# A change to a kernel

A Trainium2 kernel in Tile for eight cores. Each change is traced through the code before it is run; then its result is given, and at the end why.

## The inputs

From the reference program:

~~~python
D_MODEL = 2048
BATCH = 1
SEQ = 256
DEPTH = 2
N_META = 16
EPS = 1e-6
ATT_HEADS = 8
QK_NOPE = 128
QK_ROPE = 64
V_DIM = 128
Q_LORA = 512
KV_LORA = 256
ROPE_THETA = 10000.0
Q_BLOCK = 128
ATT_WIDTH = ATT_HEADS * V_DIM
SSM_GROUP = 16
SSM_WIDTH = D_MODEL - ATT_WIDTH
SSM_GROUPS = SSM_WIDTH // SSM_GROUP
SSM_STATE = 64
DT_MIN = 1e-3
DT_MAX = 1e-1
MIX_WIDTH = ATT_WIDTH + SSM_WIDTH
IN_COLS = Q_LORA + KV_LORA + QK_ROPE + SSM_WIDTH
D_FF = 5632
N_EXPERTS = 8
TOP_K = 2
D_FF_EXPERT = 1408
N_DENSE = (DEPTH + 1) // 2
N_MOE = DEPTH // 2
kernel_name = "hybrid_mla_s5_moe_encoder"
F32 = jnp.float32
~~~

The reference program's inputs, by name, type and shape, before any split over the cores:

~~~text
x: bfloat16 [1, 256, 2048]
meta_tokens: bfloat16 [16, 2048]
mix_norm: bfloat16 [2, 2048]
w_in: bfloat16 [2, 2048, 1856]
q_norm: bfloat16 [2, 512]
w_uq: bfloat16 [2, 512, 1536]
kv_norm: bfloat16 [2, 256]
w_ukv: bfloat16 [2, 256, 2048]
ssm_lambda_re: bfloat16 [2, 2, 64, 64]
ssm_lambda_im: bfloat16 [2, 2, 64, 64]
ssm_log_step: bfloat16 [2, 2, 64]
ssm_b_re: bfloat16 [2, 2, 64, 64, 16]
ssm_b_im: bfloat16 [2, 2, 64, 64, 16]
ssm_c_re: bfloat16 [2, 2, 64, 16, 64]
ssm_c_im: bfloat16 [2, 2, 64, 16, 64]
ssm_d: bfloat16 [2, 1024]
ssm_w_glu: bfloat16 [2, 1024, 1024]
attn_out_norm: bfloat16 [2, 1024]
ssm_out_norm: bfloat16 [2, 1024]
w_out: bfloat16 [2, 2048, 2048]
ffn_norm: bfloat16 [2, 2048]
dense_w_gate: bfloat16 [1, 2048, 5632]
dense_w_up: bfloat16 [1, 2048, 5632]
dense_w_down: bfloat16 [1, 5632, 2048]
moe_router: bfloat16 [1, 2048, 8]
moe_w_gate: bfloat16 [1, 8, 2048, 1408]
moe_w_up: bfloat16 [1, 8, 2048, 1408]
moe_w_down: bfloat16 [1, 8, 1408, 2048]
final_norm: bfloat16 [2048]
~~~

## The kernel

This version passes the check below. Parts that the changes do not touch are left out, as marked.

~~~python
import math
import numpy as np
from concourse import mybir
import concourse.bass as bass
F16 = mybir.dt.float16
BF = mybir.dt.bfloat16
F32 = mybir.dt.float32
U16 = mybir.dt.uint16
ALU = mybir.AluOpType
AF = mybir.ActivationFunctionType
AX = mybir.AxisListType
L = 272
META = 16
EPS = 1e-6
G8 = [list(range(8))]
R1, R2, R3, S, P = 0, 45056, 90112, 114688, 136960
MAGIC = 12582912.0
TWO_PI = 6.283185
def input_shard_spec():
    c8 = ("core_a", "core_b", "hbm")
    return {
        "w_uq": (None, None, c8),
# ... lines 23 to 43 left out
def _rope_consts():
    inv = 10000.0 ** (-np.arange(0, 64, 2, dtype=np.float64) / 64)
    ang = inv[:, None] * np.arange(L, dtype=np.float64)[None, :]
    c, s = np.cos(ang), np.sin(ang)
    cs = np.concatenate([c, c, s, s], 0)
    cd = np.concatenate([c, c, c, c], 0)
    sd = np.concatenate([s, s, s, s], 0)
    return cs, cd, sd
def kernel(tc, ins, outs):
    nc = tc.nc
    out = outs[0]
    V, A, PE, GP, SP = nc.vector, nc.scalar, nc.tensor, nc.gpsimd, nc.sync
# ... lines 56 to 62 left out
    NT = np.stack([nE, nE, nF, nF]).reshape(1, -1).repeat(128, 0)
    NM = np.stack([nE, nF]).reshape(1, -1).repeat(128, 0)
# ... lines 65 to 70 left out
    c4 = np.concatenate([(kk_[:, None] < kk_[None, :]).astype(np.float16), np.ones((128, 128), np.float16), np.tile(kk_[None, :].astype(np.float16), (128, 1))], 1)
# ... lines 72 to 92 left out
    with tc.manual_schedule(engines={mybir.EngineType.SP, mybir.EngineType.PE, mybir.EngineType.DVE, mybir.EngineType.Activation, mybir.EngineType.Pool}), tc.sbuf_pool(name="main", bufs=1) as pool, tc.psum_pool(name="ps", bufs=8) as pp:
        cnt = [0]
        def T(off, shape, dt, name):
            cnt[0] += 1
            return pool.tile(list(shape), dt, offset=off, name=f"{name}_{cnt[0]}", tag=f"{name}_{cnt[0]}")
        def PS():
            cnt[0] += 1
            return pp.tile([128, 512], F32, name="ps", tag="ps")
        def mm(o, l, r, st, sp):
            PE.matmul(o, lhsT=l, rhs=r, start=st, stop=sp)
        def warm(n):
            if not n:
                return
            wps = PS()
            for _ in range(n):
                mm(wps[:, :], I16[:], I16[:].unsqueeze(1).to_broadcast([128, 4, 128]), True, True)
        def xchg(dst, src, repeat=None, rearrange=None):
            with tc.collective(replica_groups=G8, shared_outs=[dst], sems=1) as cc:
                (recv,) = cc.sems
                inc = cc.remote_dma_broadcast_einops(dst.bitcast(U16), src.bitcast(U16), remote_sem=recv, repeat=repeat, rearrange=rearrange)
                cc.wait_inc(recv, inc, acquire=[dst])
        gdump = nc.dram_tensor("gdump", [16, 4], F16, kind="Internal")
        gcnt = [0]
        def gate(t):
            g = gcnt[0]
            gcnt[0] += 1
            SP.dma_start(out=gdump[g:g + 1, 0:2], in_=t)
        pof = [P + 57184]
        def small(shape, dt, name):
            n = int(np.prod(shape[1:])) * (4 if dt == F32 else 2)
            t = T(pof[0], shape, dt, name)
            pof[0] += (n + 31) // 32 * 32
            assert pof[0] <= 196608 - 512
            return t
# ... lines 127 to 133 left out
        XS = R2 + 28672
# ... lines 135 to 146 left out
        PH = C2[:, 0:4]
        NT4 = C2[:, 4:68].rearrange("p (tj d) -> p tj d", d=2)
        NM2 = C2[:, 68:100].rearrange("p (tj d) -> p tj d", d=2)
        RJ = C2[:, 100:135]
        SGN = C2[:, 135:136]
        HPI = C2[:, 136:137]
        MHALF = C2[:, 137:145]
        ident = C1[:, 0:128]
        CS = C1[:, 128:400]
        C3 = T(P + 1600, [128, 544], F32, "c3")
        COSD, SIND = C3[:, 0:272], C3[:, 272:544]
        ones_t = T(P + 3776, [128, 128], F32, "ones")
        GP.memset(ones_t[:], 1.0)
        ones = ones_t[:]
        I16 = T(P + 4288, [128, 128], F16, "i16")
        IBF = T(P + 4544, [128, 128], BF, "ibf")
# ... lines 163 to 167 left out
        H = T(P + 4800, [128, 2, L], F32, "h")
        smw = {}
        def load_win(l, part):
            w = smw.setdefault(l, {})
            if part == 0:
                w["win"] = T(S, [128, 16, 232], BF, "win")
            wi = ins["w_in"][l].rearrange("(k p) f -> p k f", p=128)
            for h in range(2):
                ks = slice(8 * h, 8 * h + 8)
                if part == 0:
                    SP.dma_start(out=w["win"][:, ks, 0:104], in_=wi[:, ks, bass.ds(pid * 104, 104)])
                else:
                    SP.dma_start(out=w["win"][:, ks, 104:232], in_=wi[:, ks, bass.ds(pid * 128 + 832, 128)])
# ... lines 181 to 193 left out
        def load_glu(l):
            w = smw[l]
            w["wglu"] = T(S + 15616, [128, 8, 128], BF, "wglu")
            SP.dma_start(out=w["wglu"][:], in_=ins["ssm_w_glu"][l].rearrange("(k p) f -> p k f", p=128))
            w["wout"] = T(S + 7424, [128, 16, 256], BF, "wout")
            for h in range(4):
                SP.dma_start(out=w["wout"][:, 4 * h:4 * h + 4, :], in_=ins["w_out"][l, 512 * h:512 * h + 512].rearrange("(k p) f -> p k f", p=128))
        rawb = T(P + 36832, [64, 2, 1024], BF, "rawb")
        rawc = T(R3 + 14848, [64, 16, 2, 64], BF, "rawc")
        def load_raw(i):
            nm = ("ssm_b_re", "ssm_b_im", "ssm_c_re", "ssm_c_im")[i]
            r = slice(32 * (i % 2), 32 * (i % 2) + 32)
            for dup in range(2):
                if i < 2:
                    SP.dma_start(out=rawb[r, dup, :], in_=ins[nm].rearrange("l d g a b -> (l d g) (a b)"))
                else:
                    SP.dma_start(out=rawc[r, :, dup, :], in_=ins[nm].rearrange("l d g a b -> (l d g) a b"))
        gsc = nc.dram_tensor("gsc", [2, 832], BF, kind="Internal")
# ... lines 212 to 223 left out
        def load_w0(k0, k1):
            for k in range(k0, k1):
                ksl = slice(128 * k, 128 * k + 128)
                SP.dma_start(out=W0[k // 8][:, k % 8, 0:704], in_=ins["dense_w_gate"][0, ksl, :])
                SP.dma_start(out=W0[k // 8][:, k % 8, 768:1408], in_=ins["dense_w_up"][0, ksl, 0:640])
        def load_w0_tail():
            for h in range(2):
                SP.dma_start(out=W0[h][:, :, 704:768], in_=ins["dense_w_up"][0, 1024 * h:1024 * h + 1024, 640:704].rearrange("(k p) f -> p k f", p=128))
# ... lines 232 to 237 left out
        def load_prm():
            for l in range(2):
                SP.dma_start(out=prm_b[0:104, l, 0:1], in_=gsc[l, bass.ds(pid * 104, 104)].unsqueeze(1))
        def load_prm2():
            for l in range(2):
                SP.dma_start(out=prm_b[:, l, 1:2], in_=ins["attn_out_norm"][l].unsqueeze(1))
                SP.dma_start(out=prm_b[:, l, 2:3], in_=ins["ssm_out_norm"][l].unsqueeze(1))
                SP.dma_start(out=prm_b[:, l, 3:5], in_=ins["ffn_norm"][l].rearrange("(k p) -> p k", p=128))
                SP.dma_start(out=prm_b[:, l, 5:7], in_=ins["mix_norm"][l, bass.ds(pid * 256, 256)].rearrange("(k p) -> p k", p=128))
                SP.dma_start(out=dtT[:, l, :], in_=ins["ssm_d"][l].rearrange("(g c) -> c g", c=16))
# ... lines 248 to 261 left out
        def load_rest0():
            SP.dma_start(out=xo[0][0:16, :], in_=ins["meta_tokens"][:, bass.ds(pid * 256, 256)])
            SP.dma_start(out=xo[0][16:128, :], in_=ins["x"][0, 0:112, bass.ds(pid * 256, 256)])
            SP.dma_start(out=xo[1][:, :], in_=ins["x"][0, 112:240, bass.ds(pid * 256, 256)])
            SP.dma_start(out=xo[2][0:16, :], in_=ins["x"][0, 240:256, bass.ds(pid * 256, 256)])
            load_glu(0)
            SP.dma_start(out=wr[:], in_=ins["moe_router"][0, bass.ds(pid * 256, 256), :].rearrange("(k p) e -> p k e", p=128))
            SP.dma_start(out=e8[:], in_=d_e8[bass.ds(pid * 128, 128), :])
            load_prm2()
            load_w0(4, 16)
            load_w0_tail()
        lamT = small([128, 2, 32], F32, "lamT")
        RAW = T(R2 + 24576, [128, 4, 16, 32], F16, "RAW")
        dtv = small([128, 32], F32, "dtv")
        def ssm_lam():
            ps = PS()
            V.tensor_copy(lamt[:, :, 1, :], lamt[:, :, 0, :])
            for i in range(2):
                mm(ps[:, 32 * i:32 * i + 32], lamt[:, i].rearrange("r a b -> r (a b)"), IBF[0:32, 0:32], True, True)
            V.tensor_copy(lamT[:].rearrange("p a b -> p (a b)"), ps[:, 0:64])
            A.activation(out=dtv[:], in_=ldt[:], func=AF.Exp)
        def ssm_raw(i):
            for h in range(2):
                ps = PS()
                for c8 in range(8):
                    c = 8 * h + c8
                    if i == 0:
                        src = rawb[:].rearrange("r u (p c) -> r c (u p)", c=16)[:, c, :]
                    else:
                        src = rawc[:, c].rearrange("r u p -> r (u p)")
                    mm(ps[:, 64 * c8:64 * c8 + 64], src, IBF[0:64, 0:64], True, True)
                A.copy(RAW[:, 2 * i:2 * i + 2, 8 * h:8 * h + 8, :], ps[:].rearrange("p (c i r) -> p i c r", c=8, i=2))
        def build_ssm(l, B0, B):
            sl = slice(16 * l, 16 * l + 16)
            n = [0]
            def sm():
                n[0] += 64
                assert n[0] <= 1536
                return T(B0 + n[0] - 64, [128, 16], F32, "bs")
            def tt(o, a, b, op):
                V.tensor_tensor(out=o, in0=a, in1=b, op=op)
            def fl2(t):
                return t.rearrange("p a b -> p (a b)")
            ZA = B0 + 1536
# ... lines 306 to 310 left out
            def nfrac(o, a, t):
                V.tensor_scalar(out=t, in0=a, scalar1=MAGIC, scalar2=None, op0=ALU.add)
                V.scalar_tensor_tensor(out=o, in0=t, scalar=MAGIC, in1=a, op0=ALU.subtract, op1=ALU.subtract)
# ... lines 314 to 344 left out
            COS = T(P + 15776, [128, 16, 35], F32, "COS")
            SIN = T(P + 18016, [128, 16, 35], F32, "SIN")
# ... lines 347 to 360 left out
            SE = GP
            def st(o, a, b, op):
                SE.tensor_tensor(out=o, in0=a, in1=b, op=op)
# ... lines 364 to 377 left out
            def pterm(o, ta, xa):
                tt(o, tT[:, ta].unsqueeze(2).to_broadcast(sh), xa.unsqueeze(1).to_broadcast(sh), ALU.mult)
            EG = T(ZA, [128, 8, 16, 16], F16, "EG")
            tmpb = T(ZA + 4096, [128, 8, 16, 16], F16, "tmpb")
            ET = T(P + 22496, [128, 16, 128], F16, "ET") if l else T(R3 + 14848, [128, 16, 192], F16, "ET")
            Fm = T(P + 26592, [128, 8, 16, 16], F16, "Fm")
            F2 = T(P + 30688, [128, 128, 16], F16, "F2")
            M = T(P + 34784, [128, 8, 128], F16, "M")
# ... lines 386 to 425 left out
            KC = T(ZA, [128, 8, 240], F16, "KC")
# ... lines 427 to 433 left out
            for q in range(4):
                ps = PS()
                for j in range(2):
                    g = 2 * q + j
                    o = ps[0:16, 240 * j:240 * j + 240]
                    PE.matmul(o[:, 112:240], lhsT=Bst[:, :, g], rhs=Ff[:, :, g], start=True, stop=False, skip_group_check=True)
                    PE.matmul(o[:, 0:128], lhsT=Bst[:, :, 8 + g], rhs=Ff[:, :, 8 + g], start=False, stop=True, skip_group_check=True)
                p2 = ps[0:16, 0:480].rearrange("p (j c) -> p j c", j=2)
                kd = KC[0:16, 2 * q:2 * q + 2, 112:128]
                A.copy(KC[0:16, 2 * q:2 * q + 2, :], p2)
                if l:
                    V.tensor_tensor(out=kd, in0=p2[:, :, 112:128], in1=td[:, 2 * q:2 * q + 2, :], op=ALU.add)
                else:
                    GP.tensor_tensor(out=kd, in0=kd, in1=td[:, 2 * q:2 * q + 2, :], op=ALU.add)
            for s in range(8 if l else 0):
                SP.dma_start(out=M[16 * s:16 * s + 16, :, :], in_=KC[0:16, :, (7 - s) * 16:(7 - s) * 16 + 128])
            yield
            for q in range(4):
                ps = PS()
                mm(ps[:, :], SW16[:], Fl[:, 512 * q:512 * q + 512], True, True)
                A.copy(F2l[:, 512 * q:512 * q + 512], ps[:])
            yield
            if l == 0:
                for q in range(4):
                    ps = PS()
                    for s in range(8):
                        mm(ps[:, 0:256].rearrange("p (j c) -> p j c", j=2), Z16[:, 112 - 16 * s:240 - 16 * s], KC[:, 2 * q:2 * q + 2, (7 - s) * 16:(7 - s) * 16 + 128], s == 0, s == 7)
                    A.copy(fl2(M[:, 2 * q:2 * q + 2]), ps[:, 0:256])
            B.update(F=Ff, F2=F2)
            yield
        def rs_tok(ms_src, n, name):
            r = T(misc(n * 4), [128, n], F32, name)
            V.tensor_scalar(out=r[:], in0=ms_src, scalar1=EPS, scalar2=None, op0=ALU.add)
            GP.tensor_tensor(out=r[:], in0=r[:], in1=MHALF[:, 0:n], op=ALU.pow)
            return r
        mof = [0]
        def misc(nbytes):
            nb = (nbytes + 31) // 32 * 32
            if mof[0] + nb > 1024:
                mof[0] = 0
            o = P + 50688 + mof[0]
            mof[0] += nb
            return o
        def rows_of(dst, cols, tts, doff, scale=None):
            diag = T(doff, [128, len(tts), 128], F32, "diag")
            V.tensor_tensor(out=diag[:], in0=ident.unsqueeze(1).to_broadcast([128, len(tts), 128]), in1=cols.unsqueeze(2).to_broadcast([128, len(tts), 128]), op=ALU.mult)
            ps = PS()
            w = tts[-1][1] - tts[0][0]
            for j, (a, b) in enumerate(tts):
                a0 = a - tts[0][0]
                mm(ps[:, a0:a0 + b - a], ones[0:b - a, :], diag[0:b - a, j, 0:b - a], True, True)
            A.copy(dst, ps[:, 0:w])
            return ps
        def part_ss(sqs, col, tts, base):
            ps = PS()
            for j, (a, b) in enumerate(tts):
                for i, s in enumerate(sqs):
                    mm(ps[:, j:j + 1], s[:, a - base:a - base + 128], col, i == 0, i == len(sqs) - 1)
            return ps
        T0 = [(0, 128), (128, 256), (256, 272)]
# ... lines 494 to 497 left out
        B = {}
        bgen = build_ssm(0, R3, B)
        next(bgen)
        XT = T(P + 6976, [128, 16, L], BF, "xt0")
        win0 = smw[0]["win"]
# ... lines 503 to 506 left out
        def xtr(k0, k1):
            for k in range(k0, k1):
                ps = PS()
                for j, (a, b) in enumerate(T0):
                    mm(ps[:, a:b], xt[j][0:b - a, 128 * k:128 * k + 128], IBF[0:b - a, 0:b - a], True, True)
                if k % 2 == 0:
                    V.tensor_copy(XT[:, k, :], ps[:, 0:L])
                else:
                    A.copy(XT[:, k, :], ps[:, 0:L])
        ss0 = small([128, 3], F32, "ss0")
# ... lines 517 to 520 left out
        def ssq(j):
            a, b = T0[j]
            if j == 2:
                A.activation(out=junk[:, 0:256], in_=xq[:], func=AF.Square, scale=2048.0 ** -0.5, accum_out=sq8[:])
                return
            A.activation(out=junk[0:b - a, :], in_=xt[j][0:b - a, :], func=AF.Square, scale=2048.0 ** -0.5, accum_out=ss0[0:b - a, j:j + 1])
        def wfold(h):
            ks = slice(8 * h, 8 * h + 8)
            gbc = lambda n: gm0[:, ks].unsqueeze(2).to_broadcast([128, 8, n])
            GP.tensor_tensor(out=wg32[:, ks], in0=win0[:, ks, 0:104], in1=gbc(104), op=ALU.mult)
            GP.tensor_copy(whi[:, ks], wg32[:, ks])
        def ufold(h):
            ks = slice(8 * h, 8 * h + 8)
            gbc = lambda n: gm0[:, ks].unsqueeze(2).to_broadcast([128, 8, n])
            GP.tensor_tensor(out=wu0[:, ks], in0=win0[:, ks, 104:232], in1=gbc(128), op=ALU.mult)
        def wfold2(h):
            ks = slice(8 * h, 8 * h + 8)
            V.tensor_tensor(out=wlo[:, ks], in0=wg32[:, ks], in1=whi[:, ks], op=ALU.subtract)
        ssq(0)
        ssq(1)
        ssq(2)
        V.tensor_reduce(out=sel8[:], in_=ident.rearrange("p (t c) -> p t c", c=8), axis=AX.X, op=ALU.add)
        ps = PS()
        mm(ps[:, 0:16], gb[:], IBF[0:16, 0:16], True, True)
        V.tensor_copy(gm0[:], ps[:, 0:16])
        xtr(0, 16)
        mC0 = T(P + 51712, [128, 2 * L + 12], F16, "mC")
        GP.memset(mC0[:], 0.0)
        wfold(0)
        wfold(1)
        ps = PS()
        mm(ps[0:16, 0:1], sel8[:], sq8[:], True, True)
        V.tensor_copy(ss0[0:16, 2:3], ps[0:16, 0:1])
        warm(4)
        rh0t = rs_tok(ss0[:], 3, "rh0")
        wfold2(0)
        wfold2(1)
        ufold(0)
        ufold(1)
        def prep0():
            V.tensor_copy(mkb[0:104, :], mkf[0:104, :])
            V.tensor_copy(prm[:, :, 0:1], prm_b[:, :, 0:1])
        def own_h():
            for m in range(2):
                ps = PS()
                for j, (a, b) in enumerate(T0):
                    mm(ps[:, a:b], xo[j][0:b - a, 128 * m:128 * m + 128], IBF[0:b - a, 0:b - a], True, True)
                A.copy(H[:, m, :], ps[:, 0:L])
        def send_A(l, gcol, q0, tts, hsq):
            w = L - q0
            n3 = len(tts)
            mA = T(P + 56064, [128, 2 * w + 2 * n3], F16, "mA")
            if n3 == 3:
                GP.memset(hsq[:, :, L:384], 0.0)
            for g in range(2):
                V.tensor_scalar(out=mA[:, g * w:(g + 1) * w], in0=H[:, g, q0:L], scalar1=prm[:, l, gcol + g:gcol + g + 1], scalar2=None, op0=ALU.mult)
            A.activation(out=hsq[:, :, 0:w], in_=H[:, :, q0:L], func=AF.Square)
            ps = part_ss([hsq[:, 0], hsq[:, 1]], onec[:, 0:1], tts, q0)
            mv = mA[:, 2 * w:].bitcast(F32)
            V.tensor_copy(mv, ps[:, 0:n3])
            XG = T(P + 6976, [128, 8, 2 * w + 2 * n3], F16, "XG")
            xchg(XG[:], mA[:], repeat="R p f -> S p R f")
            warm(10)
            ms = T(misc(12), [128, n3], F32, "msA")
            V.tensor_reduce(out=ms[:], in_=XG[:, :, 2 * w:].bitcast(F32).rearrange("p r c -> p c r"), axis=AX.X, op=ALU.add)
            r = rs_tok(ms[:], n3, "rA")
            return XG, r
        def mixer(l, get_x, rh, B, TA, W, loads, hooks):
            hk = lambda nm: hooks.get(nm, lambda: None)()
            q0 = 0 if l == 0 else META
            nq = L - q0
            tq = T0 if l == 0 else T1
            n3 = len(tq)
            XO = P + 6976
            nh = 1 if l else 2
            CW = nh * L
            psc, psu = PS(), PS()
            cws = [lambda k: W["win"][:, k, 0:104]] if l else [lambda k: whi[:, k, :], lambda k: wlo[:, k, :]]
            uw = (lambda k: W["win"][:, k, 104:232]) if l else (lambda k: wu0[:, k, :])
            Rh = T(TA + 22272, [128, L], F32, "Rh")
            for k in range(16):
# ... lines 602 to 611 left out
            if l:
                mC = T(P + 51712, [128, CW + 12], F16, "mC")
                GP.memset(mC[:], 0.0)
            else:
                mC = mC0
            c32 = T(TA + 13120, [128, L], F32, "c32")
            V.tensor_tensor(out=c32[0:104, :], in0=psc[0:104, 0:L], in1=Rh[0:104, :], op=ALU.mult)
            A.activation(out=sq[0:104, 0:L], in_=c32[0:104, :], func=AF.Square)
            if l:
                V.tensor_scalar(out=mC[0:104, 0:L], in0=c32[0:104, :], scalar1=prm[0:104, l, 0:1], scalar2=None, op0=ALU.mult)
            else:
                cg = T(TA + 20640, [128, L], F32, "cg")
                V.tensor_scalar(out=cg[0:104, :], in0=c32[0:104, :], scalar1=prm[0:104, l, 0:1], scalar2=None, op0=ALU.mult)
                V.tensor_copy(mC[0:104, 0:L], cg[0:104, :])
                V.tensor_tensor(out=mC[0:104, L:2 * L], in0=cg[0:104, :], in1=mC[0:104, 0:L], op=ALU.subtract)
            ps = PS()
            for j, (a, b) in enumerate(T0):
                mm(ps[:, j:j + 1], sq[0:104, a:a + 128], mkb[0:104, 1:2], True, True)
            for j, (a, b) in enumerate(tq):
                mm(ps[:, 3 + j:4 + j], sq[0:104, a:a + 128], mkb[0:104, 0:1], True, True)
            mv = mC[:, CW:].bitcast(F32)
            V.tensor_copy(mv[:, 0:3 + n3], ps[:, 0:3 + n3])
            CG = T(P + 36832, [128, 8, L + 12], F16, "CG") if l else T(R2 + 28672, [128, 8, CW + 12], F16, "CG")
            xchg(CG[:], mC[:], repeat="R p f -> S p R f")
            loads(0, CG[0:1, 0, 0:2])
            for k in range(8, 16):
                mm(psu[:, 0:L], uw(k), get_x(k), False, k == 15)
            hk("postC")
            def ssm():
                u16 = T(TA, [128, L], F16, "u16")
                V.tensor_tensor(out=u16[:], in0=psu[:, 0:L], in1=Rh[:], op=ALU.mult)
                ut = T(TA + 544, [34, 8, 8, 16], F16, "ut")
                for hf in range(2):
# ... lines 645 to 649 left out
                    if hf == 0:
                        V.tensor_copy(dst, srcp)
                    else:
                        A.copy(dst, srcp)
                U = T(TA + 2592, [128, 8, 34], F16, "U")
# ... lines 655 to 657 left out
                V.tensor_copy(U[:].rearrange("p g k -> p (g k)"), ps[:, 0:L])
                yield
                v = T(TA + 5312, [128, 16, 35], F32, "v")
                Gs = T(TA + 7552, [128, 16, 35], F32, "Gs")
# ... lines 662 to 665 left out
                for d in range(2):
                    p1, p2 = PS(), PS()
                    for g in range(8):
                        rhs = U[:, g, :] if d == 0 else U[:, g, ::-1]
                        cl = slice(34 * g, 34 * g + 34)
                        mm(p1[:, cl], B["ET"][:, 8 * d + g, 0:128], rhs, True, True)
                        if l == 0:
                            mm(p2[:, cl], B["ET"][:, 8 * d + g, 64:192], rhs, True, True)
                            continue
                        mm(p2[0:64, cl], B["ET"][:, 8 * d + g, 64:128], rhs, True, True)
                        mm(p2[64:128, cl], B["ET"][:, 8 * d + g, 0:64], rhs, True, True)
                    tA = T(TA + 3136, [128, 8, 34], F32, "tA")
                    tB = T(TA + 4224, [128, 8, 34], F32, "tB")
                    ds = slice(8 * d, 8 * d + 8)
                    V.tensor_tensor(out=tA[:], in0=p1[:, 0:L].rearrange("p (g k) -> p g k", g=8), in1=B["COS"][:, ds, 1:35], op=ALU.mult)
                    V.tensor_tensor(out=tB[:], in0=p2[:, 0:L].rearrange("p (g k) -> p g k", g=8), in1=B["SIN"][:, ds, 1:35], op=ALU.mult)
                    V.tensor_tensor(out=v[:, ds, 1:35], in0=tA[:], in1=tB[:], op=ALU.add)
                    V.tensor_tensor_scan(out=fl(Gs[:, ds]), data0=fl(B["D0"][:, ds]), data1=fl(v[:, ds]), initial=0.0, op0=ALU.mult, op1=ALU.add)
                    for o, tb in ((Hc, "COS"), (Hs, "SIN")):
                        ov_ = o[:, ds, 0:34] if d == 0 else o[:, ds, 33::-1]
                        V.tensor_tensor(out=ov_, in0=Gs[:, ds, 0:34], in1=B[tb][:, ds, 0:34], op=ALU.mult)
                yield
                ysb = T(TA + 544, [34, 8, 8, 16], F16, "ysb")
                for hf in range(2):
                    ps = PS()
                    for j in range(4):
                        g = 4 * hf + j
                        o = ps[0:34, 128 * j:128 * j + 128]
                        for d in range(2):
                            mm(o, Hc[:, 8 * d + g, 0:34], B["F"][:, :, 8 * d + g], d == 0, False)
                            mm(o, Hs[:, 8 * d + g, 0:34], B["F2"][:, :, 8 * d + g], False, False)
                        mm(o, U[:, g, :], B["M"][:, g, :], False, True)
                    dst = ysb[:, :, 4 * hf:4 * hf + 4, :].rearrange("k t g c -> k g t c")
                    srcp = ps[0:34, :].rearrange("k (g t c) -> k g t c", t=8, g=4)
# ... lines 700 to 717 left out
                GG = T(P + 41376, [128, 8, nq], F16, "GG")
                xchg(GG[:], mG[:], repeat="R p f -> S p R f")
                loads(1, GG[0:1, 0, 0:2])
                yield (g2, GG)
            def att():
                V.tensor_scalar(out=W["wq"][:, :, 192:224], in0=W["wq"][:, :, 160:192], scalar1=-1.0, scalar2=None, op0=ALU.mult)
                V.tensor_copy(W["wq"][:, :, 224:256], W["wq"][:, :, 128:160])
                if l == 0:
                    V.tensor_copy(selb[:], self_[:])
                msc = T(misc(24), [128, 6], F32, "msc")
                V.tensor_reduce(out=msc[:], in_=CG[:, :, CW:].bitcast(F32).rearrange("p r c -> p c r"), axis=AX.X, op=ALU.add)
                rc = rs_tok(msc[:], 6, "rc")
                rkv = rc[:, 0:3]
                yield
                Rk = T(TA + 15840, [128, L], F32, "Rk")
                rows_of(Rk[:], rkv, T0, TA + 19104)
                yield
                qn = T(XO, [128, nq], F32, "qn")
                qr = T(XO + 1088, [128, nq], F32, "qr")
                kn = T(XO + 2176, [128, L], F32, "kn")
                kr = T(XO + 3264, [128, L], F32, "kr")
                psk, pa, pb = PS(), PS(), PS()
                for h in range(nh):
                    hs = slice(h * L, h * L + L)
                    for s in range(4):
                        mm(psk[:, 0:L], W["wkv"][:, s, 0:128], CG[:, 4 + s, hs], s + h == 0, s == 3 and h == nh - 1)
                    mm(pa[:, 0:L], selb[:, 0:128], CG[:, 7, hs], h == 0, h == nh - 1)
                    mm(pb[:, 0:L], selb[:, 128:256], CG[:, 7, hs], h == 0, h == nh - 1)
                kt = T(TA + 20640, [128, L], F32, "kt")
                V.tensor_tensor(out=kt[:], in0=pa[:, 0:L], in1=COSD, op=ALU.mult)
                V.tensor_tensor(out=kr[:], in0=pb[:, 0:L], in1=SIND, op=ALU.mult)
                V.tensor_tensor(out=kr[:], in0=kr[:], in1=kt[:], op=ALU.add)
                V.tensor_tensor(out=kn[:], in0=psk[:, 0:L], in1=Rk[:], op=ALU.mult)
                yield
                psq, psr = PS(), PS()
                for o, c0 in ((psr, 128), (psq, 0)):
                    for h in range(nh):
                        for s in range(5):
                            mm(o[:, 0:nq], W["wq"][:, s, c0:c0 + 128], CG[:, s, h * L + q0:h * L + L], s + h == 0, s == 4 and h == nh - 1)
                V.tensor_tensor(out=qr[:], in0=psr[:, 0:nq], in1=CS[:, q0:L], op=ALU.mult)
                A.copy(qn[:], psq[:, 0:nq])
                sc = 192.0 ** -0.5
                srq = T(misc(12), [128, 3], F32, "srq")
                V.tensor_scalar(out=srq[:], in0=rc[:, 3:6], scalar1=sc, scalar2=None, op0=ALU.mult)
                yield
                Vv = T(XO + 4352, [128, 3, 128], F16, "Vv")
                psv = PS()
                for j, (a, b) in enumerate(T0):
                    for s in range(4):
                        mm(psv[0:b - a, 128 * j:128 * j + 128], CG[:, 4 + s, a:b], W["wkv"][:, s, 128:256], s == 0, s == 3)
                for j, (a, b) in enumerate(T0):
                    A.activation(out=Vv[0:b - a, j, :], in_=psv[0:b - a, 128 * j:128 * j + 128], func=AF.Copy, scale=rkv[0:b - a, j:j + 1])
                yield
                Pm = T(XO + 5120, [128, 3, L], F16, "Pm")
                PT = T(XO + 6752, [128, 3, nq], F16, "PT")
                mx = T(misc(12), [128, 3], F32, "mx")
                nb = T(misc(12), [128, 3], F32, "nb")
                sm_ = T(misc(12), [128, 3], F32, "sm")
                dg = T(TA + 19104, [128, 3, 128], F16, "dg")
                psS = []
                for j, (a, b) in enumerate(tq):
                    n = b - a
                    pss = PS()
                    mm(pss[0:n, 0:L], qn[:, a - q0:b - q0], kn[:], True, False)
                    mm(pss[0:n, 0:L], qr[:, a - q0:b - q0], kr[:], False, True)
                    psS.append(pss)
                    V.reduce_max(out=mx[0:n, j:j + 1], in_=pss[0:n, 0:L], axis=AX.X)
                    V.tensor_scalar(out=nb[0:n, j:j + 1], in0=mx[0:n, j:j + 1], scalar1=srq[0:n, j:j + 1], scalar2=-1.0, op0=ALU.mult, op1=ALU.mult)
                    A.activation(out=Pm[0:n, j, :], in_=pss[0:n, 0:L], func=AF.Exp, scale=srq[0:n, j:j + 1], bias=nb[0:n, j:j + 1], accum_out=sm_[0:n, j:j + 1])
# ... lines 787 to 789 left out
                for j, (a, b) in enumerate(tq):
                    n = b - a
                    V.reciprocal(out=sm_[0:n, j:j + 1], in_=sm_[0:n, j:j + 1])
                    V.tensor_scalar(out=dg[0:n, j, :], in0=ident[0:n, :], scalar1=sm_[0:n, j:j + 1], scalar2=None, op0=ALU.mult)
                    for i, (ka, kb) in enumerate(T0):
                        mm(pst[i][0:kb - ka, a - q0:b - q0], Pm[0:n, j, ka:kb], dg[0:n, j, 0:n], True, True)
                for i, (ka, kb) in enumerate(T0):
                    if i == 1:
                        V.tensor_copy(PT[0:kb - ka, i, :], pst[i][0:kb - ka, 0:nq])
                    else:
                        A.copy(PT[0:kb - ka, i, :], pst[i][0:kb - ka, 0:nq])
                pso = PS()
                for i, (ka, kb) in enumerate(T0):
                    mm(pso[:, 0:nq], Vv[0:kb - ka, i, :], PT[0:kb - ka, i, :], i == 0, i == 2)
                mO = T(P + 53408, [128, nq + 2 * n3], F16, "mO")
                sq2 = T(TA + 21728, [128, 384], BF, "sq2")
                if n3 == 3:
                    GP.memset(sq2[:, nq:], 0.0)
                A.activation(out=sq2[:, 0:nq], in_=pso[:, 0:nq], func=AF.Square)
                V.tensor_scalar(out=mO[:, 0:nq], in0=pso[:, 0:nq], scalar1=prm[:, l, 1:2], scalar2=None, op0=ALU.mult)
                ps = part_ss([sq2[:]], onec[:, 1:2], tq, q0)
                mv = mO[:, nq:].bitcast(F32)
                V.tensor_copy(mv, ps[:, 0:n3])
                OG = T(P + 36832, [128, 8, nq + 2 * n3], F16, "OG")
                xchg(OG[:], mO[:], repeat="R p f -> S p R f")
                yield OG
            gs, ga = ssm(), att()
            next(gs)
            hk("postU")
            next(ga)
            hk("att0")
            next(ga)
            hk("att0b")
            next(ga)
            next(gs)
            hk("rot")
            next(ga)
            hk("att1b")
            next(ga)
            hk("att1")
            g2, GG = next(gs)
            next(ga)
            OG = next(ga)
            def glu():
# ... lines 834 to 839 left out
                V.scalar_tensor_tensor(out=g2[:], in0=th[:], scalar=1.0, in1=g2[:], op0=ALU.add, op1=ALU.mult)
                mS = T(P + 52832, [128, nq + 2 * n3], F16, "mS")
                sq3 = T(TA + 14208, [128, 384], BF, "sq3")
                if n3 == 3:
                    GP.memset(sq3[:, nq:], 0.0)
                A.activation(out=sq3[:, 0:nq], in_=g2[:], func=AF.Square, scale=0.25)
                V.tensor_scalar(out=mS[:, 0:nq], in0=g2[:], scalar1=prm[:, l, 2:3], scalar2=0.25, op0=ALU.mult, op1=ALU.mult)
                ps = part_ss([sq3[:]], onec[:, 1:2], tq, q0)
                mv = mS[:, nq:].bitcast(F32)
                V.tensor_copy(mv, ps[:, 0:n3])
                SG = T(P + 45728, [128, 8, nq + 2 * n3], F16, "SG")
                xchg(SG[:], mS[:], repeat="R p f -> S p R f")
                return SG
            SG = glu()
            def omm(pw, buf, kb0, m):
                for k in range(8):
                    mm(pw[m][:, 0:nq], W["wout"][:, kb0 + k, 128 * m:128 * m + 128], buf[:, k, 0:nq], k == 0, k == 7)
            def oadd(pw, R, m):
                t = T(TA + 3136 + 1088 * m, [128, nq], F32, "wo")
                V.tensor_tensor(out=t[:], in0=pw[m][:, 0:nq], in1=R[:], op=ALU.mult)
                V.tensor_tensor(out=H[:, m, q0:L], in0=H[:, m, q0:L], in1=t[:], op=ALU.add)
            po, pz = [PS(), PS()], [PS(), PS()]
            def orow_r(buf):
                ms = T(misc(12), [128, n3], F32, "ms")
                V.tensor_reduce(out=ms[:], in_=buf[:, :, nq:].bitcast(F32).rearrange("p r c -> p c r"), axis=AX.X, op=ALU.add)
                return rs_tok(ms[:], n3, "rs")
            def orow_R(r, ro):
                R = T(ro, [128, nq], F32, "R")
                rows_of(R[:], r[:], tq, TA + 19104)
                return R
# ... lines 870 to 872 left out
            RO = orow_R(rO, TA + 16928)
# ... lines 874 to 879 left out
            RS = orow_R(rS, TA + 18016)
            oadd(pz, RS, 0)
            oadd(pz, RS, 1)
        def glu_hid(pg, pu, R, R05, n, hid_out, i, base, rows=128):
            a = T(base, [128, n], F32, "ga")
            b = T(base + 1088, [128, n], F32, "gb")
            t = T(base + 2176 + 1088 * (i % 2), [128, n], F32, "gt")
            V.tensor_tensor(out=a[0:rows], in0=pg, in1=R[0:rows], op=ALU.mult)
            V.tensor_tensor(out=b[0:rows], in0=pu, in1=R05[0:rows], op=ALU.mult)
            A.activation(out=t[0:rows], in_=a[0:rows], func=AF.Tanh, scale=0.5)
            V.scalar_tensor_tensor(out=t[0:rows], in0=t[0:rows], scalar=1.0, in1=a[0:rows], op0=ALU.add, op1=ALU.mult)
            V.tensor_tensor(out=hid_out, in0=t[0:rows], in1=b[0:rows], op=ALU.mult)
        def loads0(step, t):
            if step == 0:
                gate(t)
                load_rest0()
        def rows0():
            prep0()
            next(bgen)
            next(bgen)
        def postC0():
            ssm_raw(0)
        def postU0():
            ssm_raw(1)
            next(bgen)
            next(bgen)
        def nx():
            next(bgen)
        def nxx():
            next(bgen)
            next(bgen)
        def nx2():
            next(bgen)
            next(bgen)
            warm(4)
            next(bgen)
        def att1():
            for _ in bgen:
                pass
            A.activation(out=sq8[:], in_=sq8[:], func=AF.Exp)
            V.tensor_copy(prm[:, :, 1:8], prm_b[:, :, 1:8])
            own_h()
# ... lines 922 to 925 left out
        DD = T(R3, [128, 6, 2048], BF, "DD")
# ... lines 927 to 935 left out
        MG = [T(R2 + 22528 * i, [128, 8, 1408], BF, "MG") for i in range(2)]
        MU = [T(R1 + 22528 * i, [128, 8, 1408], BF, "MU") for i in range(2)]
        def load_moe(t, nm, k0, k1):
            for k in range(k0, k1):
                SP.dma_start(out=t[k // 8][:, k % 8, :], in_=ins[nm][0, 0, 128 * k:128 * k + 128, :])
        B1 = {}
        bgen = build_ssm(1, R2 + 28672, B1)
        RF = T(P + 49024, [128, L], F32, "RF")
# ... lines 944 to 988 left out
        NQ = 256
# ... lines 990 to 993 left out
        def loads1(step, t):
            gate(t)
            if step == 0:
                load_moe(MU, "moe_w_up", 0, 16)
# ... lines 998 to 1003 left out
        V.tensor_tensor(out=wrg[:], in0=wr[:], in1=prm[:, 1, 3:5].unsqueeze(2).to_broadcast([128, 2, 8]), op=ALU.mult)
# ... lines 1005 to 1029 left out
        for k in range(11):
            t, kk = (MD1, k) if k < 6 else (MD2, k - 6)
            SP.dma_start(out=t[:, kk, :], in_=ins["moe_w_down"][0, 0, 128 * k:128 * k + 128, :])
        qo = [P + 27392]
        def Q(shape, dt, name):
            n = int(np.prod(shape[1:])) * (2 if dt in (F16, BF) else 4)
            t = T(qo[0], shape, dt, name)
            qo[0] += (n + 31) // 32 * 32
            assert qo[0] <= P + 28640
            return t
        lgm = Q([128, 2, 9], F32, "lgm")
        V.tensor_reduce(out=lgm[:].rearrange("p j c -> p (j c)"), in_=XT2[:, :, 512:548].bitcast(F32).rearrange("p r c -> p c r"), axis=AX.X, op=ALU.add)
        rr = rs_tok(lgm[:, :, 8], 2, "rr")
        lg = Q([128, 2, 8], F32, "lg")
        V.tensor_tensor(out=lg[:], in0=lgm[:, :, 0:8], in1=rr[:].unsqueeze(2).to_broadcast([128, 2, 8]), op=ALU.mult)
        m8 = Q([128, 2, 8], F32, "m8")
        for j in range(2):
            V.max(out=m8[:, j, :], in_=lg[:, j, :])
        lo8 = Q([128, 2, 8], F32, "lo8")
        V.tensor_tensor(out=lo8[:], in0=lg[:], in1=e8[:].unsqueeze(1).to_broadcast([128, 2, 8]), op=ALU.mult)
        lo = Q([128, 2], F32, "lo")
        V.tensor_reduce(out=lo[:], in_=lo8[:], axis=AX.X, op=ALU.add)
        mask = Q([128, 2], F32, "mask")
        V.tensor_tensor(out=mask[:], in0=lo[:], in1=m8[:, :, 1], op=ALU.is_ge)
# ... lines 1054 to 1056 left out
        mm(psp[:, 0:1], TRI, mask16[:, 0:1], True, True)
        mm(psp[:, 1:2], TRI, mask16[:, 1:2], True, False)
        mm(psp[:, 1:2], ON16, mask16[:, 0:1], False, True)
        mm(psp[:, 2:3], ON16, mask16[:, 0:1], True, False)
        mm(psp[:, 2:3], ON16, mask16[:, 1:2], False, True)
        mr = Q([128, 2], F32, "mr")
        V.tensor_tensor(out=mr[:], in0=mask[:], in1=rr[:], op=ALU.mult)
        pos = Q([128, 4], F32, "pos")
        V.tensor_copy(pos[:, 0:3], psp[:, 0:3])
        ST = T(P + 19872, [128, 2, 128], F16, "ST")
        SG_ = T(P + 20896, [128, 2, 128], F16, "SGt")
        S2 = T(P + 20384, [128, 2, 128], F16, "S2")
        XA = T(P + 45728, [128, 16, 128], F16, "XA")
        hid = T(P + 24576, [128, 11, 128], F16, "hid1")
        Y = T(P + 15776, [128, 2048], F16, "Y")
# ... lines 1072 to 1077 left out
        ga = Q([128, 2, 2], F32, "ga")
        V.tensor_tensor(out=ga[:, :, 0], in0=m8[:, :, 1], in1=m8[:, :, 0], op=ALU.subtract)
        V.tensor_tensor(out=ga[:, :, 1], in0=lo[:], in1=m8[:, :, 0], op=ALU.subtract)
        A.activation(out=ga[:], in_=ga[:], func=AF.Exp)
        go = Q([128, 2], F32, "go")
        V.tensor_scalar(out=go[:], in0=ga[:, :, 0], scalar1=2.0, scalar2=2.0, op0=ALU.mult, op1=ALU.add)
        V.reciprocal(out=go[:], in_=go[:])
        V.tensor_tensor(out=go[:], in0=go[:], in1=ga[:, :, 1], op=ALU.mult)
        V.tensor_tensor(out=go[:], in0=go[:], in1=mask[:], op=ALU.mult)
        def moe_gather():
            for q in range(4):
                ps = PS()
                for i in range(4):
                    k = 4 * q + i
                    for j in range(2):
                        mm(ps[:, 128 * i:128 * i + 128], XT2[:, k // 2, 256 * j + 128 * (k % 2):256 * j + 128 * (k % 2) + 128], ST[:, j, :], j == 0, j == 1)
                o = XA[:, 4 * q:4 * q + 4, :].rearrange("p a b -> p (a b)")
                if q % 2 == 0:
                    V.tensor_copy(o, ps[:])
                else:
                    A.copy(o, ps[:])
        def moe_s2():
            for j in range(2):
                V.tensor_scalar(out=SG_[:, j, :], in0=IOTA, scalar1=pos[:, j:j + 1], scalar2=go[:, j:j + 1], op0=ALU.is_equal, op1=ALU.mult)
            ps = PS()
            for j in range(2):
                mm(ps[:, 128 * j:128 * j + 128], SG_[:, j, :], I16[:], True, True)
            A.copy(S2[:].rearrange("p j t -> p (j t)"), ps[:, 0:256])
# ... lines 1106 to 1141 left out
        with tc.If(nrt > 128):
# ... lines 1143 to 1146 left out
            moe_s2()
            moe_ffn(False)
        xchg(dst[:], src[:], rearrange="R p S m t -> S p R m t")
        pf = PS()
        for r in range(8):
            mm(pf[:], I16[:], dst[:, r].rearrange("p m t -> p (m t)"), r == 0, False)
        mm(pf[:], I16[:], rdst[:].rearrange("p r g t -> p (r g t)"), False, True)
        gfb = T(P + 15776, [128, 16], BF, "gfb")
        SP.dma_start(out=gfb[:], in_=ins["final_norm"].rearrange("(k p) -> p k", p=128))
        gf = T(P + 15840, [128, 16], F32, "gf")
        V.tensor_copy(gf[:], gfb[:])
        hf = T(P + 15936, [128, 16, 32], F32, "hf")
        V.tensor_tensor(out=hf[:], in0=pf[:].rearrange("p (m t) -> p m t", m=16), in1=gf[:].unsqueeze(2).to_broadcast([128, 16, 32]), op=ALU.mult)
        sqf = T(P + 17984, [128, 16, 32], BF, "sqf")
        A.activation(out=sqf[:].rearrange("p m t -> p (m t)"), in_=pf[:], func=AF.Square)
        psn = PS()
        for q in range(4):
            for m in range(16):
                mm(psn[32 * q:32 * q + 32, 0:1], sqf[:, m, :], onec[:, 0:1], m == 0, m == 15)
        pso = PS()
        for q in range(4):
            for j in range(4):
                mm(pso[32 * q:32 * q + 32, 128 * j:128 * j + 128], hf[:, 4 * q + j, :], ident, True, True)
        msf = T(P + 19008, [128, 1], F32, "msf")
        V.tensor_copy(msf[:], psn[:, 0:1])
        rf = rs_tok(msf[:], 1, "rf")
        mF = T(P + 19072, [128, 512], BF, "mF")
        V.tensor_scalar(out=mF[:], in0=pso[:], scalar1=rf[:, 0:1], scalar2=None, op0=ALU.mult)
        FG = T(P + 6976, [128, 8, 512], BF, "FG")
        xchg(FG[:], mF[:], repeat="R p f -> S p R f")
        ov = out[0].rearrange("(r t) (q f) -> q t r f", r=8, q=4)
        for q in range(4):
            SP.dma_start(out=ov[q], in_=FG[32 * q:32 * q + 32])
~~~

## The check

Each version is built for the chip and then run in the instruction-level simulator with its race detector on. The run must end, and the outputs must be finite and agree with the reference within bounds. A version can fail by a data race, a semaphore race, a deadlock, NaN or inf, wrong values, a read of memory that it has not written, or a refusal by the build. The simulator fills memory that was never written with NaN and refuses most reads of bytes that still belong to an earlier tile. Tile gives a tile its slot at its first write; tiles of one tag take their slots in the order in which the code first writes them, while other ready work may be reordered; a deadlock over slots is found when the kernel is built. The race detector takes semaphore waits and drains, with what follows from them, as order. Queue order serves between TensorE's matmuls and transposes, except in the row-tile case below; on another engine it does not order a compute instruction's write after an earlier compute instruction's read, whatever the distance. It also counts as data races, when nothing orders them, two engines on one PSUM bank and 32-partition quadrant, reads included; two matmuls from different row tiles of one tiling mode into one bank and quadrant; and two Pool instructions in which different Q7 cores both read or both write the same 16 partitions, the cores being counted from each operand's start partition. A wait on an engine's compute instruction covers its earlier compute instructions. Most reads of SBUF or PSUM bytes last written under another tensor's name are refused, padding included.

## Change 1, to the kernel above

~~~diff
--- before.py
+++ after.py
@@ -461,10 +461,12 @@
                     A.copy(fl2(M[:, 2 * q:2 * q + 2]), ps[:, 0:256])
             B.update(F=Ff, F2=F2)
             yield
-        def rs_tok(ms_src, n, name):
+        def rs_tok(ms_src, n, name, eps=False):
             r = T(misc(n * 4), [128, n], F32, name)
-            V.tensor_scalar(out=r[:], in0=ms_src, scalar1=EPS, scalar2=None, op0=ALU.add)
-            GP.tensor_tensor(out=r[:], in0=r[:], in1=MHALF[:, 0:n], op=ALU.pow)
+            if eps:
+                V.tensor_scalar(out=r[:], in0=ms_src, scalar1=EPS, scalar2=None, op0=ALU.add)
+                ms_src = r[:]
+            GP.tensor_tensor(out=r[:], in0=ms_src, in1=MHALF[:, 0:n], op=ALU.pow)
             return r
         mof = [0]
         def misc(nbytes):
@@ -475,13 +477,11 @@
             mof[0] += nb
             return o
         def rows_of(dst, cols, tts, doff, scale=None):
-            diag = T(doff, [128, len(tts), 128], F32, "diag")
-            V.tensor_tensor(out=diag[:], in0=ident.unsqueeze(1).to_broadcast([128, len(tts), 128]), in1=cols.unsqueeze(2).to_broadcast([128, len(tts), 128]), op=ALU.mult)
             ps = PS()
             w = tts[-1][1] - tts[0][0]
             for j, (a, b) in enumerate(tts):
                 a0 = a - tts[0][0]
-                mm(ps[:, a0:a0 + b - a], ones[0:b - a, :], diag[0:b - a, j, 0:b - a], True, True)
+                mm(ps[:, a0:a0 + b - a], cols[0:b - a, j:j + 1].to_broadcast([b - a, 128]), ident[0:b - a, 0:b - a], True, True)
             A.copy(dst, ps[:, 0:w])
             return ps
         def part_ss(sqs, col, tts, base):
@@ -552,7 +552,7 @@
         mm(ps[0:16, 0:1], sel8[:], sq8[:], True, True)
         V.tensor_copy(ss0[0:16, 2:3], ps[0:16, 0:1])
         warm(4)
-        rh0t = rs_tok(ss0[:], 3, "rh0")
+        rh0t = rs_tok(ss0[:], 3, "rh0", True)
         wfold2(0)
         wfold2(1)
         ufold(0)
@@ -577,7 +577,7 @@
             A.activation(out=hsq[:, :, 0:w], in_=H[:, :, q0:L], func=AF.Square)
             ps = part_ss([hsq[:, 0], hsq[:, 1]], onec[:, 0:1], tts, q0)
             mv = mA[:, 2 * w:].bitcast(F32)
-            V.tensor_copy(mv, ps[:, 0:n3])
+            V.tensor_scalar(out=mv, in0=ps[:, 0:n3], scalar1=EPS / 8, scalar2=None, op0=ALU.add)
             XG = T(P + 6976, [128, 8, 2 * w + 2 * n3], F16, "XG")
             xchg(XG[:], mA[:], repeat="R p f -> S p R f")
             warm(10)
@@ -630,7 +630,7 @@
             for j, (a, b) in enumerate(tq):
                 mm(ps[:, 3 + j:4 + j], sq[0:104, a:a + 128], mkb[0:104, 0:1], True, True)
             mv = mC[:, CW:].bitcast(F32)
-            V.tensor_copy(mv[:, 0:3 + n3], ps[:, 0:3 + n3])
+            V.tensor_scalar(out=mv[:, 0:3 + n3], in0=ps[:, 0:3 + n3], scalar1=EPS / 8, scalar2=None, op0=ALU.add)
             CG = T(P + 36832, [128, 8, L + 12], F16, "CG") if l else T(R2 + 28672, [128, 8, CW + 12], F16, "CG")
             xchg(CG[:], mC[:], repeat="R p f -> S p R f")
             loads(0, CG[0:1, 0, 0:2])
@@ -674,6 +674,7 @@
                             continue
                         mm(p2[0:64, cl], B["ET"][:, 8 * d + g, 64:128], rhs, True, True)
                         mm(p2[64:128, cl], B["ET"][:, 8 * d + g, 0:64], rhs, True, True)
+                    yield
                     tA = T(TA + 3136, [128, 8, 34], F32, "tA")
                     tB = T(TA + 4224, [128, 8, 34], F32, "tB")
                     ds = slice(8 * d, 8 * d + 8)
@@ -809,7 +810,7 @@
                 V.tensor_scalar(out=mO[:, 0:nq], in0=pso[:, 0:nq], scalar1=prm[:, l, 1:2], scalar2=None, op0=ALU.mult)
                 ps = part_ss([sq2[:]], onec[:, 1:2], tq, q0)
                 mv = mO[:, nq:].bitcast(F32)
-                V.tensor_copy(mv, ps[:, 0:n3])
+                V.tensor_scalar(out=mv, in0=ps[:, 0:n3], scalar1=EPS / 8, scalar2=None, op0=ALU.add)
                 OG = T(P + 36832, [128, 8, nq + 2 * n3], F16, "OG")
                 xchg(OG[:], mO[:], repeat="R p f -> S p R f")
                 yield OG
@@ -817,11 +818,20 @@
             next(gs)
             hk("postU")
             next(ga)
-            hk("att0")
-            next(ga)
-            hk("att0b")
-            next(ga)
-            next(gs)
+            if l == 0:
+                hk("att0")
+                next(ga)
+                hk("att0b")
+                next(ga)
+                next(gs)
+                next(gs)
+                next(gs)
+            else:
+                next(gs)
+                next(ga)
+                next(ga)
+                next(gs)
+                next(gs)
             hk("rot")
             next(ga)
             hk("att1b")
@@ -846,7 +856,7 @@
                 V.tensor_scalar(out=mS[:, 0:nq], in0=g2[:], scalar1=prm[:, l, 2:3], scalar2=0.25, op0=ALU.mult, op1=ALU.mult)
                 ps = part_ss([sq3[:]], onec[:, 1:2], tq, q0)
                 mv = mS[:, nq:].bitcast(F32)
-                V.tensor_copy(mv, ps[:, 0:n3])
+                V.tensor_scalar(out=mv, in0=ps[:, 0:n3], scalar1=EPS / 8, scalar2=None, op0=ALU.add)
                 SG = T(P + 45728, [128, 8, nq + 2 * n3], F16, "SG")
                 xchg(SG[:], mS[:], repeat="R p f -> S p R f")
                 return SG
@@ -1039,7 +1049,7 @@
             return t
         lgm = Q([128, 2, 9], F32, "lgm")
         V.tensor_reduce(out=lgm[:].rearrange("p j c -> p (j c)"), in_=XT2[:, :, 512:548].bitcast(F32).rearrange("p r c -> p c r"), axis=AX.X, op=ALU.add)
-        rr = rs_tok(lgm[:, :, 8], 2, "rr")
+        rr = rs_tok(lgm[:, :, 8], 2, "rr", True)
         lg = Q([128, 2, 8], F32, "lg")
         V.tensor_tensor(out=lg[:], in0=lgm[:, :, 0:8], in1=rr[:].unsqueeze(2).to_broadcast([128, 2, 8]), op=ALU.mult)
         m8 = Q([128, 2, 8], F32, "m8")
@@ -1168,7 +1178,7 @@
             for j in range(4):
                 mm(pso[32 * q:32 * q + 32, 128 * j:128 * j + 128], hf[:, 4 * q + j, :], ident, True, True)
         msf = T(P + 19008, [128, 1], F32, "msf")
-        V.tensor_copy(msf[:], psn[:, 0:1])
+        V.tensor_scalar(out=msf[:], in0=psn[:, 0:1], scalar1=EPS, scalar2=None, op0=ALU.add)
         rf = rs_tok(msf[:], 1, "rf")
         mF = T(P + 19072, [128, 512], BF, "mF")
         V.tensor_scalar(out=mF[:], in0=pso[:], scalar1=rf[:, 0:1], scalar2=None, op0=ALU.mult)
~~~

### Trace

1. Hunks in order.
   - `rs_tok`: gains `eps=False`. The VectorE add of EPS is optional, and the GpSimd `pow` reads `ms_src` directly.
   - `rows_of`: the `diag` tile and its VectorE multiply go. The stationary operand becomes `cols[0:b - a, j:j + 1].to_broadcast([b - a, 128])`, the moving one `ident`.
   - `rh0t`: passes True.
   - `send_A`, `mixer` (mC), `att` (mO), `glu` (mS): the statistics copy becomes an add of EPS/8.
   - `ssm`: a `yield` inside `for d in range(2)`, holding `p1`, `p2` (PSUM tag "ps", 8 slots).
   - Generator driver: split by `l`; layer 1 drops hooks "att0", "att0b".
   - `rr`: passes True. `msf`: adds the full EPS.

2. `rows_of` values. Previously out[m,n] = sum over k of 1 * ident[k,n] * cols[k]. Now out[m,n] = sum over k of cols[k,j] * ident[k,n] = cols[n,j]. For T0, j=2: b-a=16, stationary [16,128], moving [16,16], output columns 256..271. The sizes match. Both operands are F32, both start at partition 0, and the output covers 128 partitions of one bank. The stationary has column step 0; the Trainium skill gives the fast-weight-load step range as -1,023 to 1,024 and excludes fp32 from that path, so nothing in the operand is out of range. `ident` is a constant view of `C1`, already read by the old code. Values agree.

3. Waits that leave with `diag`. The chain was Pool (pow), VectorE (diag), PE. Now PE reads the `misc` bytes of `r` directly. The tile is tracked by name, so Tile puts the Pool-to-PE wait on it, and a later reuse of the misc ring waits on that PE read. Misc sizes per call do not change, so the ring positions are as before.

4. `rs_tok` operands. Pool reads `ms_src`: SBUF tiles `ms`, `msc`, `msf`, or `r` itself; none is PSUM. `MHALF` has 8 columns and n is at most 6. With eps True, `r` is written by VectorE and then rewritten in place by Pool, as before.

5. Does every caller with eps False receive EPS elsewhere? send_A: 8 ranks each add 1.25e-7, and the reduce over r sums 8 of them, 1e-6. mO and mS: the same, with columns 0:n3 all written. msf: adds EPS once, with no rank sum. rh0 and rr: True. Partitions 16..127 of a third column come from zeroed padding (`GP.memset(hsq[:, :, L:384], 0.0)`), and the add covers all 128 partitions, so they hold EPS, not 0. The remaining caller is `rc`.

6. `rc`, layer 0. n3 = 3, `mC` has 2L+12 halves, so `mv` is 6 floats. `mv[:, 0:3 + n3]` is 0:6, all biased. Each sums to at least 1e-6, and pow gives at most about 1000. Finite.

7. `rc`, layer 1. q0 = 16, nq = 256. T1 is in left-out lines, but its length is fixed by printed ones: the router reads `XT2[:, :, 512:548]`, 36 halves = 18 floats = 2 columns of 9; the padding memsets run only for n3 == 3; and 256 tokens need two tiles of 128. So n3 = 2. `mC` is [128, 272+12]; `mv = mC[:, CW:]` is 6 floats. The add writes `mv[:, 0:5]`. Column 5 keeps what `GP.memset(mC[:], 0.0)` left: exactly 0.

8. Follow column 5. `xchg` sends all of mC, so CG holds 0 there from each of 8 ranks. `V.tensor_reduce(out=msc[:], ...)` covers 6 columns: msc[:,5] = 0 on all 128 partitions. Before the change, `rs_tok(msc[:], 6, "rc")` added 1e-6 and gave 1000. Now `GP.tensor_tensor(out=r[:], in0=ms_src, in1=MHALF[:, 0:n], op=ALU.pow)` computes 0 to the power -0.5, which is inf. Is some later line between that removes it? None: the pow reads msc directly.

9. Does the inf spread? `V.tensor_scalar(out=srq[:], in0=rc[:, 3:6], scalar1=sc, ...)` reads columns 3..5 and writes inf into srq[:,2]. The softmax loop over tq takes j = 0, 1 only, so srq[:,2] reaches no score. `rkv` is rc[:,0:3], finite. The outputs would stay finite; the inf exists in two instruction results on every core.

10. Generator count. ssm yields: after U, d=0, d=1, after the loop, then (g2, GG). Layer 0: one next, then three, then `g2, GG = next(gs)`: 5. Layer 1: 1, then 1, then 2, then the last: 5. ga: after the first next, two more before "rot" in both branches. Counts match.

11. PSUM slots in layer 1 with the early `next(gs)`. p1, p2 of d=0 are written, then `rows_of` takes one, psk/pa/pb three: six, and d=1's pair, which follows the reads by tA and tB in code order, makes eight, the tag's slots. All reads of the first pair stand before the writes of a ninth tile in code order, so no slot cycle forms. Bytes: tA, tB at TA+3136..5312 are first written after the yield; Rk (TA+15840) and kt (TA+20640) lie apart from v (ending TA+7552) and Gs (ending TA+9792). Hc and Hs offsets are left out.

12. The hooks given to layer 1 are in left-out lines. Dropping "att0" and "att0b" there cannot be judged.

13. The EPS/8 adds read PSUM with one tensor input on VectorE and write F32 into SBUF: legal. The engine and its neighbours are those of the copies they replace.

14. Weighing. Ordering, slots and operand rules close. The one fault is step 8: the unused sixth statistics column in layer 1 loses its epsilon, and the pow makes inf on any schedule. It reaches no output, so the result depends on inf being counted where it arises; with that, the run is forecast to stop at the layer 1 `rc` pow. Otherwise the values would agree.

Verdict before the run: it produces NaN or inf (chance of passing: 30 in 100).

### Result

The version produced NaN or inf.

~~~text
concourse.bass_interp.WorkerFailure: Worker process crashed during simulation: 1 (exit code 1), 2 (exit code 1), 3 (exit code 1), 4 (exit code 1), 5 (exit code 1), 6 (exit code 1), 7 (exit code 1), 8 (exit code 1)
Worker 1 raised bass_rust.NonfiniteError: rc_376_1940 has 128 nonfinite elements, 33.33333333333333%
(The other workers' errors are in this exception's `raised`, and on stderr.)
~~~

## Trying a fix

Steps 7 to 9 found it: column 5 of `rc` in layer 1, unbiased and zero before `pow`. The message's 128 nonfinite elements at 33.33% imply 384 elements, the three columns `rc[:, 3:6]` that `srq` reads; all six would give 16.67%. Taking only `3 + n3` columns removes the inf.

~~~diff
--- before.py
+++ after.py
@@ -728,5 +728,5 @@
                 msc = T(misc(24), [128, 6], F32, "msc")
                 V.tensor_reduce(out=msc[:], in_=CG[:, :, CW:].bitcast(F32).rearrange("p r c -> p c r"), axis=AX.X, op=ALU.add)
-                rc = rs_tok(msc[:], 6, "rc")
+                rc = rs_tok(msc[:, 0:3 + n3], 3 + n3, "rc")
                 rkv = rc[:, 0:3]
                 yield
@@ -760,5 +760,5 @@
                 sc = 192.0 ** -0.5
                 srq = T(misc(12), [128, 3], F32, "srq")
-                V.tensor_scalar(out=srq[:], in0=rc[:, 3:6], scalar1=sc, scalar2=None, op0=ALU.mult)
+                V.tensor_scalar(out=srq[:, 0:n3], in0=rc[:, 3:3 + n3], scalar1=sc, scalar2=None, op0=ALU.mult)
                 yield
                 Vv = T(XO + 4352, [128, 3, 128], F16, "Vv")
~~~

Layer 1 now raises five biased columns to the power; layer 0 still takes six. The softmax loop reads only the `n3` written columns of `srq`. The misc ring is unchanged, since 20 and 24 bytes both round to 32. What remains is a fault hidden behind the stop: the hooks dropped in layer 1, the byte ranges in left-out lines around the early `next(gs)`, or a race. None is visible in printed lines, so a pass is likely. Chance of passing: 80 in 100.

The patched version passed the check.

The run confirms that the unbiased sixth column was the one fault: the early `next(gs)` and the hooks dropped in layer 1 pass as well. The patched version was not run on a chip. The patch cures the fault, since the `pow` no longer takes that zero, and it gives up no overlap and no part of the change. `msc` still sums the sixth column, unread; writing EPS / 8 into that float is another way to mend it.

## Why change 1 failed

The rule is arithmetic from the code plus the checker's refusal of nonfinite values: zero to the power -0.5 is inf, so a column that can be zero, and whose root a later instruction reads, needs its epsilon before the `pow` takes it. In the earlier kernel the add of EPS inside `rs_tok` made the unused column 1e-6, so the pow gave about 1000.

On a chip the inf would reach only `srq[:, 2]`, which the layer 1 loop over two tiles does not read, so only the checker objects.

The trace in hindsight. The verdict was right. Step 14 has the place wrong: it expected the run to stop at the layer 1 `rc` pow, with the inf counted where it arises, while the message fits the later read for `srq`. Steps 7 and 8 decided the verdict and hold. Step 11 holds: at the second of the else branch's three `next(gs)` the code has tA and tB of d=0 read p1 and p2 before it issues the d=1 matmuls, whose pair makes eight tiles in code order. The patched version keeps that order. The first result settles the doubt of step 14: an inf that reaches no output does count, here once an instruction reads it. Step 7 inferred T1's length, and step 12 left the layer 1 hooks unjudged, both over left-out lines; the patched version passed without calling "att0" and "att0b" there.

To carry over. When an epsilon moves from the point of a reciprocal root to the producers of its input, check that every column the root reads and that can be zero is one to which a producer adds the epsilon, above all where the width varies by layer; a column that only a memset filled with zero is not.
